# A change to a kernel

A Trainium2 kernel in raw Bass. Each change is traced through the code before it is run; then its result is given, and at the end why.

## The inputs

From the reference program:

~~~python
D_MODEL = 1024
BATCH = 1
SEQ = 1024
DEPTH = 1
CHUNK = 64
Q_BLOCK = 2 * CHUNK
N_META = 16
HEAD_DIM = 64
MIX_WIDTH = D_MODEL
ATTN_WIDTH = MIX_WIDTH // 2
CONV_WIDTH = MIX_WIDTH - ATTN_WIDTH
N_ATTN_HEADS = ATTN_WIDTH // HEAD_DIM
N_MIX_GROUPS = MIX_WIDTH // HEAD_DIM
CONV_K = 3
SPLIT_SIZES = (ATTN_WIDTH, ATTN_WIDTH, ATTN_WIDTH, N_ATTN_HEADS, CONV_WIDTH, CONV_WIDTH, CONV_WIDTH)
IN_WIDTH = sum(SPLIT_SIZES)
N_GROUPS = 4
EXPERTS_PER_GROUP = 8
N_EXPERTS = N_GROUPS * EXPERTS_PER_GROUP
TOP_K = 2
D_EXPERT = D_MODEL // 2
MOE_BLOCK = 128
EPS = 1e-6
kernel_name = "hymba_fox_shortconv_hmoe_block"
_drawn_inputs = setup_inputs
def setup_inputs(seed: int = 0) -> dict:
    key = jax.random.key(seed)
    ks = jax.random.split(key, 20)
    f32 = jnp.float32
    nrm = lambda k, shape, scale: jax.random.normal(k, shape, f32) * scale
    return {
        'x': nrm(ks[0], (BATCH, SEQ, D_MODEL), 1.0),
        'meta_tokens': nrm(ks[1], (N_META, D_MODEL), 1.0),
        'attn_norm': 1.0 + nrm(ks[2], (DEPTH, D_MODEL), 0.02),
        'w_in': nrm(ks[3], (DEPTH, D_MODEL, IN_WIDTH), D_MODEL ** -0.5),
        'b_forget': jax.random.uniform(ks[4], (DEPTH, N_ATTN_HEADS), f32, 1.0, 4.0),
        'conv_w': nrm(ks[5], (DEPTH, CONV_K, CONV_WIDTH), CONV_K ** -0.5),
        'mix_norm': 1.0 + nrm(ks[6], (DEPTH, MIX_WIDTH), 0.02),
        'w_out': nrm(ks[7], (DEPTH, MIX_WIDTH, D_MODEL), MIX_WIDTH ** -0.5),
        'ffn_norm': 1.0 + nrm(ks[8], (DEPTH, D_MODEL), 0.02),
        'w_router_group': nrm(ks[9], (DEPTH, D_MODEL, N_GROUPS), D_MODEL ** -0.5),
        'b_router_group': nrm(ks[10], (DEPTH, N_GROUPS), 0.01),
        'w_router_expert': nrm(ks[11], (DEPTH, D_MODEL, N_EXPERTS), D_MODEL ** -0.5),
        'b_router_expert': nrm(ks[12], (DEPTH, N_EXPERTS), 0.01),
        'w_gate': nrm(ks[13], (DEPTH, N_EXPERTS, D_MODEL, D_EXPERT), D_MODEL ** -0.5),
        'w_up': nrm(ks[14], (DEPTH, N_EXPERTS, D_MODEL, D_EXPERT), D_MODEL ** -0.5),
        'w_down': nrm(ks[15], (DEPTH, N_EXPERTS, D_EXPERT, D_MODEL), D_EXPERT ** -0.5),
        'final_norm': 1.0 + nrm(ks[16], (D_MODEL,), 0.02),
    }
def setup_inputs(seed=0):
    import zlib
    import numpy as np
    out = dict(_drawn_inputs(seed))
    spreads = {}
    factors = {'ffn_norm': 3.03, 'b_router_group': 6.559, 'b_router_expert': 6.368, 'final_norm': 2.858}
    for name, (base, spread) in spreads.items():
        noise = np.random.default_rng([zlib.crc32(name.encode()), seed]).standard_normal(out[name].shape)
        drawn = base * np.exp(spread * noise) if base else spread * noise
        out[name] = __import__('jax').numpy.asarray(drawn.astype(out[name].dtype))
    for name, factor in factors.items():
        out[name] = (out[name] * factor).astype(out[name].dtype)
    return out
~~~

## The kernel

This version passes the check below. Parts that the changes do not touch are left out, as marked.

~~~python
import concourse.bass as bass
from concourse import mybir
from contextlib import ExitStack
F32 = mybir.dt.float32
F32R = mybir.dt.float32r
BF16 = mybir.dt.bfloat16
I32 = mybir.dt.int32
ACT = mybir.ActivationFunctionType
ALU = mybir.AluOpType
AX = mybir.AxisListType
P = 128
SEQ, META, D = 1024, 16, 1024
L = SEQ + META
NT = SEQ // P
KD = D // P
# ... lines 16 to 23 left out
BLK = 96
OVB = 2 * SEQ // BLK // 2 * 2 + 2
NBLK = NE + OVB
UNITS, UNIT = 6, 2048
NB_LESS = SEQ // BLK
BANK = 512
CH = 348
LP = 3 * CH
CHUNKS = [(b * CH, CH) for b in range(3)]
# ... lines 33 to 44 left out
def wait_apart(eng, sem, value, passed):
    eng.wait_ge(sem, value)
    eng.sem_inc(passed, 1)
class Core:
    def __init__(self, nc, ctx):
        self.nc, self.ctx, self.scope, self.spent = nc, ctx, ctx, []
# ... lines 51 to 57 left out
    def ps(self, ctx, name, shape, dt=F32):
        return ctx.enter_context(self.nc.psum_tensor(name, shape, dt))
def constants(c, nc, begin):
    made = c.sem("const_made")
    steps = [
        (c.ident, 0.0), (c.maskneg, 0.0), (c.blkavg, 0.0), (c.tri, 1.0), (c.ones_bf, 1.0), (c.ident_bf, 0.0)]
    with nc.Block() as block:
# ... lines 65 to 81 left out
        def _(dve):
            dve.wait_ge(made, len(steps))
            nc.vector.memset(c.blkavg[0:HD, 0:HD], 1.0 / HD)
            nc.vector.memset(c.blkavg[HD:P, HD:P], 1.0 / HD)
            nc.vector.memset(c.eps[:], EPS)
def three_passes(nc, out, xh, xl, wh, wl, first, last):
    nc.tensor.matmul(out, xh, wh, start=first, stop=False)
    nc.tensor.matmul(out, xh, wl, start=False, stop=False)
    return nc.tensor.matmul(out, xl, wh, start=False, stop=last)
PASSES = 3 * KD
def project(nc, c, outs, wh, wl, cols, m=P, a=0, b=PASSES):
    for n_pass in range(a, b):
        k = n_pass // 3
        w, z = ((wh, c.zh), (wh, c.zl), (wl, c.zh))[n_pass % 3]
# ... lines 96 to 101 stand in the diff
    if i % 2:
        if len(groups[-1]) <= 2:
            groups[-1].append("meta")
        else:
            groups.append(["meta"])
    return groups
def mixers(c, nc, x, meta_tokens, attn_norm, w_in, b_forget, conv_w, mix_norm):
    GR = [tile_groups(i) for i in range(NT)] * 2
    STEPS = 2 * NT
    before = [sum(len(g) for g in GR[:s]) for s in range(STEPS + 1)]
# ... lines 112 to 116 left out
    WT = 6
    NEXT = WT
    cuts = [(0, 8, 12, 16, 20, PASSES)] + [(0, 5, 10, 15, 20, PASSES)] * 2
    filler = {5 * t + a: (3 + t, cuts[t][a], cuts[t][a + 1]) for t in range(3) for a in range(5)}
    filler.update({STEPS - 1: (NEXT, 0, 7), STEPS: (NEXT, 7, 16), STEPS + 1: (NEXT, 16, PASSES)})
    with ExitStack() as ctx:
        raw = [c.sb(ctx, f"a_raw{s}", [P, KD, P], F32) for s in range(2)]
        wh = [c.sb(ctx, f"a_wh{t}", [P, KD, P], F32R) for t in range(2)]
        wl = [c.sb(ctx, f"a_wl{t}", [P, KD, P], F32R) for t in range(2)]
        qs = c.sb(ctx, "a_qs", [P, 2, SEQ], F32R)
# ... lines 127 to 134 left out
        tp = [c.sb(ctx, f"a_tp{s}", [P, L], F32) for s in range(2)]
        meta_probs = c.sb(ctx, "a_meta_probs", [P, META], F32)
# ... lines 137 to 140 left out
        den = c.sb(ctx, "a_den", [P, STEPS], F32)
        rden = c.sb(ctx, "a_rden", [P, STEPS], F32)
        taps = c.sb(ctx, "v_taps", [P, TAPS * FT], F32)
        u = c.sb(ctx, "v_u", [P, LP], F32)
        cv = c.sb(ctx, "v_cv", [P, LP], F32)
        f_w, f_wh, f_wl = (c.sb(ctx, "f_" + n, [P, KD, HEADS], dt) for n, dt in (("w", F32), ("wh", F32R), ("wl", F32R)))
        f_bias = c.sb(ctx, "f_bias", [HEADS, 1], F32)
        f_y, f_mag, f_soft, f_log, f_cum, f_one = (b[0:HEADS, 0:L] for b in (u, cv, tp[0], o, tp[1], cb))
        F = {n: c.sem("f_" + n) for n in ("w_in", "w_hi", "w_lo", "multiplied", "y_done", "mag_done", "exp_done",
# ... lines 150 to 161 stand in the diff
        rows = [META] + [P] * NT
        starts = [0] + [META + t * P for t in range(NT)]
        xt = [c.mx[:, s, :] for s in range(3)]
        zt = [c.mx[:, 3 + s, :] for s in range(3)]
        gain = c.mx[:, 6, :]
        ss, ms, rs = (c.sb(ctx, "n_" + n, [P, PIECES], F32) for n in ("ss", "ms", "rs"))
        ring = [pt[:], po[:], pj[:, 2 * BANK:3 * BANK]]
        N = {n: c.sem("n_" + n) for n in ("gain_in", "squared", "logged", "rooted", "scaled", "turned", "hi", "lo", "mixg_in")}
        x_in = [c.sem(f"n_x_in{s}") for s in range(3)]
# ... lines 171 to 173 left out
        def load_first_weights(sp, t):
            col = (Q0, K0)[t]
            sp.dma_start(raw[t][:], w_in[0, :, col:col + P].rearrange("(k p) n -> p k n", p=P)).then_inc(raw_in[t], 16)
# ... lines 177 to 184 left out
        def banks(ps):
            return [ps[:, b * BANK:b * BANK + CH] for b in range(3)]
        def turned_half(n, h):
            return ring[(2 * n + h) % 3].rearrange("p (k t) -> p k t", t=P)[:, :, 0:rows[n]]
        def in_chunks(sb):
            return sb.rearrange("p (b n) -> p b n", n=CH)
        def by_chunk(ps):
            return ps.rearrange("p (b n) -> p b n", n=BANK)[:, :, 0:CH]
        halves = [pj[:, 0:BANK], pj[:, BANK:2 * BANK]]
        q_cols = [(META, BANK), (META + BANK, BANK)]
        OUTS = [halves, banks(s3), banks(pj), banks(pj), banks(pj), halves, halves]
        COLS = [q_cols, CHUNKS, CHUNKS, CHUNKS, CHUNKS, q_cols, q_cols]
# ... lines 197 to 199 left out
        def width(i):
            return META + P * (i + 1)
        def sides(final):
            cuts = (0, BANK, SEQ) if final else (0, SEQ)
            return list(enumerate(zip(cuts, cuts[1:])))
        with nc.Block() as block:
            @block.sync
            def _(sp):
                def load(i, t):
                    sp.wait_ge(S["split_lo"], i * WT + (t + 1))
                    col = (Q0, K0, V0, X0, C0, B0, Q0 + P, K0 + P)[t]
                    sp.dma_start(raw[t % 2][:], w_in[0, :, bass.ds(i * P + col, P)].rearrange("(k p) n -> p k n", p=P)
# ... lines 212 to 228 left out
                def pair(i, final):
                    def bias(h):
# ... lines 231 to 234 left out
                    bias(0)
                    for t in range(3, WT):
                        load(i, t)
                    bias(1)
                    for t in range(WT, WT + 2):
# ... lines 240 to 245 left out
            def _(pool):
                pool.wait_ge(S["blanks_made"], 7)
                rows = [c.xrows[r:r + HD, :] for r in range(0, (NE + 2) * BLK, HD)] + [c.yrows[r:r + HD, :] for r in range(NE * BLK, NBLK * BLK, HD)]
                for n, to in enumerate(rows):
                    if n % 5 == 0:
                        pool.wait_ge(S["projected"], 4 + n // 5)
                    pool.dma_start(to, kl[lower, 1, 0:D].bitcast(F32)).then_inc(c.rows_blanked, 16)
                pool.wait_ge(c.rows_blanked, 16 * len(rows))
            @block.scalar
            def _(act):
                nc.scalar.preload_act_table_set(LN_AND_EXP)
                nc.scalar.activation(ident_r[:], c.ident[:], ACT.Copy).then_inc(S["masks_made"], 1)
                nc.scalar.activation(mask_r[:], c.maskneg[:], ACT.Copy).then_inc(S["masks_made"], 1)
                def split_high(i, t):
                    act.wait_ge(raw_in[t % 2], i * (16 * WT // 2) + 16 * (t // 2 + 1))
                    act.wait_ge(S["projected"], i * WT + (t + 1))
                    nc.scalar.activation(wh[t % 2][:], raw[t % 2][:], ACT.Copy).then_inc(S["split_hi"], 1)
                def root(n):
# ... lines 264 to 270 left out
                    nc.scalar.activation(ms[0:m, at], ss[0:m, at], ACT.Ln, scale=1.0 / D, bias=c.eps[0:m, 0:1]
# ... lines 272 to 274 left out
                def turned_high(n):
                    for h in range(2):
                        act.wait_ge(N["turned"], 2 * n + h + 1)
                        nc.scalar.activation(c.zh[:, 4 * h:4 * h + 4, starts[n]:starts[n] + rows[n]],
                                             turned_half(n, h), ACT.Copy).then_inc(N["hi"], 1)
# ... lines 280 to 282 left out
                nc.scalar.activation(f_wh[:], f_w[:], ACT.Copy).then_inc(F["w_hi"], 1)
# ... lines 284 to 296 left out
                nc.scalar.activation(f_soft, f_mag, ACT.Ln, bias=1.0).then_inc(F["soft_done"], 1)
                def pair(i, final):
                    def split(t):
                        split_high(i, t)
                    def projected(t):
                        act.wait_ge(S["projected"], i * WT + (t + 3))
                    def softmax(s):
                        w = width(s % NT)
                        act.wait_ge(S["topped"], i * STEPS + (STEPS + s + 1))
                        nc.scalar.activation(tp[s % 2][:, 0:w], tp[s % 2][:, 0:w], ACT.Exp, bias=ntop[:, s:s + 1],
                                             accum_out=den[:, s:s + 1]).then_inc(S["probs"], 1)
                    projected(0)
                    nc.scalar.activation(qs[lower, 0, :], pj[lower, 0:SEQ], ACT.Copy, scale=HD ** -0.5)
                    nc.scalar.activation(qs[upper, 1, :], pj[upper, 0:SEQ], ACT.Copy, scale=HD ** -0.5).then_inc(S["q_hi"], 1)
                    split(2)
                    projected(1)
                    for h in range(2):
                        for to in (own_half[h], other_half[h]):
# ... lines 315 to 323 stand in the diff
                        f = own_half[h]
                        nc.scalar.activation(v2[:, 0:NT, h, f], vt[:, :, f], ACT.Copy)
                        last = nc.scalar.activation(v2[0:META, NT, h, f], s3[0:META, 2 * BANK + f.start:2 * BANK + f.stop],
                                                    ACT.Copy)
                    last.then_inc(S["v_hi"], 1)
                    split(4)
                    for s in range(STEPS + 2):
                        if s == 5:
                            projected(3)
                            nc.scalar.activation(in_chunks(cv[:]), by_chunk(pj[:]), ACT.Copy).then_inc(S["x_copied"], 1)
                            split(5)
                        if s >= 3 and s % 2 == 1:
# ... lines 336 to 338 left out
                            nc.scalar.activation(half[g % 2][own_half[h], :],
                                                 po[other_half[h], 0:2 * P],
                                                 ACT.Copy).then_inc(S["half_copied"], 1)
                        if s == 0:
                            softmax(0)
                        if 1 <= s <= STEPS:
# ... lines 345 to 347 left out
                            for a, group in enumerate(GR[r]):
                                n = before[r] + a
                                act.wait_ge(S["turned"], i * NGR + (n + 1))
                                cols = slice((r % 2) * P, (r % 2) * P + P)
                                tiles = [kt for kt in group if kt != "meta"]
                                if tiles:
                                    ins = nc.scalar.activation(
                                        pth[:, tiles[0]:tiles[-1] + 1, cols],
                                        pt[:, 0:len(tiles) * P].rearrange("p (t q) -> p t q", q=P), ACT.Copy)
                                if "meta" in group:
                                    at = len(tiles) * P
                                    ins = nc.scalar.activation(pth[0:META, NT, :], pt[0:META, at:at + 2 * P], ACT.Copy)
# ... lines 360 to 362 left out
                        if s == 10 and not final:
                            split(NEXT)
                        if s == STEPS - 1:
                            act.wait_ge(S["gated"], i + 1)
                            nc.scalar.activation(u[:, 0:SEQ], cv[:, 0:SEQ], ACT.Square).then_inc(S["c_squared"], 1)
                            if not final:
                                split(NEXT + 1)
                        if s == STEPS:
                            act.wait_ge(S["c_averaged"], i + 1)
                            nc.scalar.activation(u[:, 0:SEQ], s3[:, 0:SEQ], ACT.Ln, bias=c.eps[:, 0:1]).then_inc(S["c_ln"], 1)
                            act.wait_ge(S["c_ln"], i + 1)
                            nc.scalar.activation(u[:, 0:SEQ], u[:, 0:SEQ], ACT.Exp, scale=-0.5).then_inc(S["c_rooted"], 1)
                    for n, (a, b) in sides(final):
                        act.wait_ge(S["o_scaled"], i + (n + 1))
# ... lines 377 to 383 stand in the diff
                    pair(i, False)
                pair(PAIRS - 1, True)
            @block.vector
            def _(dve):
                chain = Chain(dve, S["own"])
                link = chain.link
                dve.sem_inc(S["split_lo"], 2)
                dve.sem_inc(S["topped"], STEPS)
                dve.sem_inc(S["o_added"], 1)
                def split_low(i, t):
                    dve.wait_ge(S["split_hi"], i * WT + (t + 1))
                    nc.vector.tensor_tensor(wl[t % 2][:], raw[t % 2][:], wh[t % 2][:].bitcast(F32),
                                            ALU.subtract).then_inc(S["split_lo"], 1)
                for blank in (kl[lower, 1, :], kl[upper, 0, :], v2[:, NT, :, :], pth[:, NT, :], ptl[:, NT, :]):
                    nc.vector.memset(blank.bitcast(F32), 0.0).then_inc(S["blanks_made"], 1)
                link(nc.vector.memset(f_one, 1.0))
                nc.vector.memset(c.zh[:, :, L:LP].bitcast(F32), 0.0).then_inc(S["blanks_made"], 1)
                nc.vector.memset(c.zl[:, :, L:LP].bitcast(F32), 0.0).then_inc(S["blanks_made"], 1)
# ... lines 402 to 427 left out
                for b, (at, n) in enumerate((at, min(n, L - at)) for at, n in CHUNKS):
                    last = nc.vector.tensor_scalar(f_y[:, at:at + n], s3[0:HEADS, b * BANK:b * BANK + n], f_bias[:, 0:1],
# ... lines 430 to 437 left out
                dve.wait_ge(S["blanks_made"], 7)
# ... lines 439 to 441 left out
                def pair(i, final):
                    def split(t):
                        split_low(i, t)
                    dve.wait_ge(S["q_hi"], i + 1)
                    nc.vector.scalar_tensor_tensor(out=qs[upper, 0, :], in0=pj[lower, 0:SEQ], scalar=HD ** -0.5,
                                                   in1=qs[lower, 0, :].bitcast(F32), op0=ALU.mult, op1=ALU.subtract)
                    nc.vector.scalar_tensor_tensor(out=qs[lower, 1, :], in0=pj[upper, 0:SEQ], scalar=HD ** -0.5,
                                                   in1=qs[upper, 1, :].bitcast(F32), op0=ALU.mult,
                                                   op1=ALU.subtract).then_inc(S["q_lo"], 1)
                    split(2)
                    dve.wait_ge(S["k_hi"], i + 1)
                    for h in range(2):
                        f = own_half[h]
                        last = nc.vector.tensor_tensor(in_chunks(kl[f, h, :]), by_chunk(s3[f, :]),
                                                       in_chunks(kh[f, h, :]).bitcast(F32), ALU.subtract)
                    last.then_inc(S["k_lo"], 1)
                    split(3)
                    dve.wait_ge(S["v_hi"], i + 1)
                    vt = s3[:, 0:SEQ].rearrange("p (t f) -> p t f", f=P)
                    for h in range(2):
                        f, g = own_half[h], other_half[h]
                        nc.vector.tensor_tensor(v2[:, 0:NT, h, g], vt[:, :, f], v2[:, 0:NT, h, f].bitcast(F32),
                                                ALU.subtract)
                        last = nc.vector.tensor_tensor(v2[0:META, NT, h, g],
# ... lines 466 to 472 stand in the diff
                            if s % 2 == 0:
                                nc.vector.tensor_copy(meta_probs[:], tp[0][:, 0:META]).then_inc(S["meta_kept"], 1)
                        if s < STEPS:
                            h, w = s // NT, width(s % NT)
                            dve.wait_ge(S["scored"], i * STEPS + (s + 1))
                            if s % NT == 0:
                                dve.wait_ge(S["cb_in"], i * 32 + (16 * h + 16))
                            if s % 2 == 0 and s >= 2:
                                dve.wait_ge(S["meta_kept"], i * NPV + s // 2)
                            dve.sem_inc(S["passed"], 1)
                            link(nc.vector.tensor_tensor_reduce(tp[s % 2][:, 0:w], s3[:, 0:w], cb[:, 0:w], 1.0, NEG,
# ... lines 484 to 489 stand in the diff
                            at = (g % (NPV // 2)) * 2 * P
                            dve.wait_ge(S["half_copied"], i * NPV + (g + 1))
                            nc.vector.tensor_tensor(o[f, at:at + 2 * P], po[f, 0:2 * P],
                                                    half[g % 2][f, :], ALU.add).then_inc(S["o_added"], 1)
                        if 1 <= s <= STEPS:
                            r = s - 1
                            for a, group in enumerate(GR[r]):
                                n = before[r] + a
                                dve.wait_ge(S["pt_hi"], i * NGR + (n + 1))
                                cols = slice((r % 2) * P, (r % 2) * P + P)
                                tiles = [kt for kt in group if kt != "meta"]
                                if tiles:
                                    kt = slice(tiles[0], tiles[-1] + 1)
                                    ins = nc.vector.tensor_tensor(
                                        ptl[:, kt, cols], pt[:, 0:len(tiles) * P].rearrange("p (t q) -> p t q", q=P),
                                        pth[:, kt, cols].bitcast(F32), ALU.subtract)
                                if "meta" in group:
                                    at = len(tiles) * P
                                    ins = nc.vector.tensor_tensor(ptl[0:META, NT, :], pt[0:META, at:at + 2 * P],
                                                                  pth[0:META, NT, :].bitcast(F32), ALU.subtract)
                                ins.then_inc(S["pt_lo"], 1)
                        if s == 6:
                            split(5)
                        if s == 9:
                            dve.wait_ge(S["x_copied"], i + 1)
                            dve.wait_ge(S["projected"], i * WT + 7)
                            nc.vector.tensor_tensor(in_chunks(u[:]), in_chunks(cv[:]), by_chunk(pj[:]),
                                                    ALU.mult).then_inc(S["u_done"], 1)
                        if s in (10, 11, 12):
                            t = s - 10
                            src = u[:, META - (TAPS - 1) + t:META - (TAPS - 1) + t + SEQ]
                            w = taps[:, bass.ds(i + t * FT, 1)]
                            if t == 0:
                                dve.wait_ge(S["u_done"], i + 1)
                                link(nc.vector.tensor_scalar(cv[:, 0:SEQ], src, w, None, ALU.mult))
                            else:
                                link(nc.vector.scalar_tensor_tensor(out=cv[:, 0:SEQ], in0=src, scalar=w,
                                                                    in1=cv[:, 0:SEQ], op0=ALU.mult, op1=ALU.add))
                        if s == 13 and not final:
                            split(NEXT)
                        if s == STEPS - 2:
                            dve.wait_ge(S["projected"], i * WT + 8)
                            nc.vector.tensor_tensor(cv[:, 0:SEQ], cv[:, 0:SEQ], pj[:, 0:SEQ], ALU.mult).then_inc(S["gated"], 1)
                        if s == STEPS:
# ... lines 534 to 536 left out
                            nc.vector.tensor_copy(tp[0][:, 0:SEQ].rearrange("p (t h f) -> p t h f", t=NT, h=2),
                                                  rden[:].rearrange("p (h t o) -> p t h o", h=2, o=1).to_broadcast(
                                                      [P, NT, 2, HD])).then_inc(S["rden_done"], 1)
                            if not final:
                                split(NEXT + 1)
                    def mix(value, root, col, a=0, b=SEQ):
                        return nc.vector.scalar_tensor_tensor(
                            out=c.mx[:, bass.ds(i + col, 1), a:b].rearrange("p o t -> p (o t)"), in0=value[:, a:b],
                            scalar=c.mixg[:, bass.ds(i + col, 1)], in1=root[:, a:b], op0=ALU.mult, op1=ALU.mult)
                    dve.wait_ge(S["spread"], i + 1)
                    dve.wait_ge(S["o_added"], i * NPV + (NPV + 1))
                    ins = nc.vector.tensor_tensor(o[:, 0:BANK], o[:, 0:BANK], s3[:, 2 * BANK:3 * BANK], ALU.mult)
                    if final:
                        ins.then_inc(S["o_scaled"], 1)
                    nc.vector.tensor_tensor(o[:, BANK:SEQ], o[:, BANK:SEQ], pt[:], ALU.mult).then_inc(S["o_scaled"], 1)
                    dve.wait_ge(S["c_rooted"], i + 1)
                    link(mix(cv, u, PAIRS))
                    for n, (a, b) in sides(final):
                        dve.wait_ge(S["rooted"], i + (n + 1))
                        mix(o, tp[1], 0, a, b).then_inc(S["mixed"], 1)
# ... lines 557 to 562 left out
            def _(pe):
                pe.sem_inc(S["projected"], 2)
                def scores(s):
                    h, q = s // NT, s % NT
                    ps, w = s3, width(q)
                    pieces = [(a, min(BANK, w - a)) for a in range(0, w, BANK)]
                    for at, n in pieces:
                        for k in (kh, kl):
                            mm = nc.tensor.matmul(ps[:, at:at + n], qs[:, h, q * P:(q + 1) * P], k[:, h, at:at + n],
                                                  start=k is kh, stop=k is kl)
                        a = max(at, w - P)
                        if a < at + n:
                            mm = nc.tensor.matmul(ps[:, a:at + n], ident_r[:], mask_r[:, a - (w - P):at + n - (w - P)],
                                                  start=False, stop=True, skip_group_check=True)
                    mm.then_inc(S["scored"], 1)
                def tile(i, t, a=0, b=PASSES):
                    if a == 0:
                        pe.wait_ge(S["split_lo"], i * WT + (t + 3))
                    mm = project(nc, c, OUTS[t], wh[t % 2], wl[t % 2], COLS[t], a=a, b=b)
                    if b == PASSES:
                        mm.then_inc(S["projected"], 1)
                pe.wait_ge(S["masks_made"], 2)
                pe.wait_ge(S["blanks_made"], 7)
                def turn(n):
                    m = rows[n]
                    pe.wait_ge(N["scaled"], n + 1)
                    for h in range(2):
                        if 2 * n + h >= 3:
                            pe.wait_ge(N["lo"], 2 * n + h - 2)
                        for k in range(4):
                            mm = nc.tensor.transpose(turned_half(n, h)[:, k, :], zt[n % 3][0:m, (4 * h + k) * P:(4 * h + k + 1) * P],
                                                     c.ident[0:m, 0:m])
                        mm.then_inc(N["turned"], 1)
                def forget(b, lo=0, hi=PASSES):
                    return project(nc, c, [s3[0:HEADS, b * BANK:b * BANK + CH]], f_wh, f_wl, [CHUNKS[b]], HEADS, lo, hi)
                def first_q(b, lo=0, hi=PASSES):
                    return project(nc, c, [halves[b]], wh[0], wl[0], [q_cols[b]], a=lo, b=hi)
                for n in range(PIECES):
                    turn(n)
# ... lines 602 to 605 left out
                    if n == 5:
                        forget(0, 12, PASSES)
                        pe.wait_ge(S["split_lo"], 3)
                        pe.wait_ge(N["lo"], 2 * 5)
                    if 5 <= n <= 7:
                        first_q(0, 8 * (n - 5), 8 * (n - 4))
                pe.wait_ge(N["lo"], 2 * 7)
                forget(1)
                pe.wait_ge(N["lo"], 2 * PIECES)
                forget(2).then_inc(F["multiplied"], 1)
# ... lines 616 to 624 stand in the diff
                            return [None] * 3
# ... lines 626 to 646 stand in the diff
                        parts = filler_parts(s)
                        if s == 0:
                            fill(parts[0])
                            pe.wait_ge(S["v_lo"], i + 1)
                        if s < STEPS:
                            if s >= 1:
                                pe.wait_ge(S["topped"], i * STEPS + (STEPS + s))
                            scores(s)
                        if s >= 1:
                            fill(parts[0])
                        if s >= 3 and s % 2 == 1:
# ... lines 658 to 661 left out
                            out = po[:, 0:2 * P]
# ... lines 663 to 671 left out
                        if 1 <= s <= STEPS:
                            r = s - 1
                            pe.wait_ge(S["probs"], i * STEPS + (r + 1))
                            for a, group in enumerate(GR[r]):
# ... lines 676 to 679 left out
                                for kt in group:
                                    if kt == "meta":
                                        pe.wait_ge(S["meta_kept"], i * NPV + (r + 1) // 2)
                                        for b, probs in enumerate((meta_probs[:], tp[1][:, 0:META])):
                                            mm = nc.tensor.transpose(pt[0:META, at + b * P:at + (b + 1) * P],
                                                                     probs, c.ident[:])
                                    else:
                                        mm = nc.tensor.transpose(pt[:, at:at + P],
                                                                 tp[r % 2][:, META + kt * P:META + (kt + 1) * P],
                                                                 c.ident[:])
                                    at += P
                                mm.then_inc(S["turned"], 1)
                                fill(parts[1 + a] if a < 2 else None)
                        elif s > STEPS:
                            pe.wait_ge(S["rden_done"], i + 1)
                            pe.wait_ge(S["pt_lo"], i * NGR + NGR)
                            for t in range(NT):
                                out = s3[:, 2 * BANK + t * P:2 * BANK + (t + 1) * P] if t < NT // 2 else \
                                    pt[:, (t - NT // 2) * P:(t - NT // 2 + 1) * P]
                                mm = nc.tensor.transpose(out, tp[0][:, t * P:(t + 1) * P], c.ident[:])
                            mm.then_inc(S["spread"], 1)
                            fill(parts[1])
                            fill(parts[2])
                        else:
                            fill(parts[1])
                            fill(parts[2])
# ... lines 706 to 716 stand in the diff
def output_projection(c, nc, x, w_out, ffn_norm, w_rg, b_rg, w_re, b_re, w_gate, w_up, w_down):
    NR = NG + NE
    SLOTS = 4
    TOP = float(NE * BLK)
    with ExitStack() as ctx:
        raw = [c.raw[s // 2][:, s % 2 * D:(s % 2 + 1) * D] for s in range(SLOTS)]
        wh = c.sb(ctx, "o_wh", [P, KD, D], F32R)
        wl = c.sb(ctx, "o_wl", [P, KD, D], F32R)
# ... lines 725 to 747 left out
        both = f("both", [P, NT, NE], BF16)
        ph = [c.ps(ctx, f"o_ph{s}", [P, D]) for s in range(2)]
        pz = c.ps(ctx, "o_pz", [P, D])
        pl = c.ps(ctx, "o_pl", [P, BANK])
        pr = c.ps(ctx, "o_pr", [P, BANK])
        S = {n: c.sem("o_" + n) for n in ("w_hi", "w_lo", "m_hi", "m_lo", "multiplied", "h2_done", "squared", "logged", "rooted",
                                          "z2_done", "turned", "t_copied", "logits", "logits_out", "made", "marked",
                                          "ranked", "placed", "weighed", "gained", "own")}
# ... lines 756 to 767 left out
        with nc.Block() as block:
            @block.sync
            def _(sp):
# ... lines 771 to 787 left out
                for t in range(NT):
# ... lines 789 to 793 left out
                    if t == 0:
                        sp.wait_ge(S["w_lo"], KD)
                        for e, kind, j in [(0, 0, 2), (0, 1, 3), (0, 2, 4), (0, 3, 5), (1, 0, 0), (1, 1, 1)]:
                            to, src = unit(c.raw[j], kind, e, w_gate, w_up, w_down)
                            sp.dma_start(to, src).then_inc(c.raw_in[j], 16)
# ... lines 799 to 817 left out
            def _(act):
                def mix_high(t):
                    if t >= 2:
                        act.wait_ge(S["multiplied"], 2 * t - 2)
                    nc.scalar.activation(mh[t % 2][:], mix_tile(t), ACT.Copy).then_inc(S["m_hi"], 1)
                def weigh(t):
                    act.wait_ge(S["marked"], t + 1)
                    nc.scalar.activation(gexp[:, t, :], c.logits[:, t, 0:NG], ACT.Exp, bias=ngmax[:, t:t + 1],
# ... lines 826 to 828 left out
                for k in range(KD):
                    act.wait_ge(raw_in[k % SLOTS], 16 * (k // SLOTS + 1))
                    nc.scalar.activation(wh[:, k, :], raw[k % SLOTS], ACT.Copy).then_inc(S["w_hi"], 1)
                    if k == 3:
                        mix_high(1)
                for t in range(NT):
# ... lines 835 to 840 left out
                    nc.scalar.activation(ms[:, at], ss[:, at], ACT.Ln, scale=1.0 / D, bias=c.eps[:, 0:1]).then_inc(S["logged"], 1)
# ... lines 842 to 846 left out
                    nc.scalar.activation(z2t[t % 2][:], pz[:], ACT.Copy).then_inc(S["t_copied"], 1)
# ... lines 848 to 851 left out
            def _(dve):
                link = Chain(dve, S["own"]).link
# ... lines 854 to 899 left out
                for k in range(KD):
                    dve.wait_ge(S["w_hi"], k + 1)
                    V.tensor_tensor(wl[:, k, :], raw[k % SLOTS], wh[:, k, :].bitcast(F32), ALU.subtract).then_inc(S["w_lo"], 1)
# ... lines 903 to 937 left out
            def _(pe):
                def product(t, k, b):
                    n = slice(b * BANK, (b + 1) * BANK)
                    return three_passes(nc, ph[t % 2][:, n], mh[t % 2][:, k, :], ml[t % 2][:, k, :], wh[:, k, n], wl[:, k, n],
# ... lines 942 to 947 left out
                def products(t, b, ks):
                    for k in ks:
                        mm = product(t, k, b)
                    if k == KD - 1:
                        mm.then_inc(S["multiplied"], 1)
# ... lines 953 to 957 left out
                for t in range(NT):
                    ahead = t + 1 < NT
                    if ahead:
# ... lines 961 to 970 left out
                    for k in range(KD):
                        pe.wait_ge(S["h2_done"], 2 * t + k // 4 + 1)
                        mm = nc.tensor.transpose(pz[:, k * P:(k + 1) * P], mix_tile(t)[:, k, :], c.ident[:])
                    mm.then_inc(S["turned"], 1)
                    if ahead:
# ... lines 976 to 983 left out
                    for k in range(KD):
                        mm = nc.tensor.matmul(pl[:, t % 2 * P:t % 2 * P + NR], z2t[t % 2][:, k * P:(k + 1) * P], wrg[:, k, :],
                                              start=k == 0, stop=k == KD - 1)
                    mm.then_inc(S["logits"], 1)
                    if ahead:
# ... lines 989 to 995 left out
def experts(c, nc, ctx, tag, pairs, block0, w_gate, w_up, w_down):
    dynamic = pairs is None
    RING = 4
    raw = c.raw
    if not dynamic:
        wh = [c.sb(ctx, f"{tag}_wh{s}", [P, UNIT], F32R) for s in range(RING)]
        wl = [c.sb(ctx, f"{tag}_wl{s}", [P, UNIT], F32R) for s in range(RING)]
# ... lines 1003 to 1011 left out
        pg = c.ps(ctx, tag + "_pg", [BLK, BANK])
        pu = c.ps(ctx, tag + "_pu", [BLK, BANK])
        px = c.ps(ctx, tag + "_px", [P, D])
        phid = c.ps(ctx, tag + "_phid", [P, BANK])
        py = c.ps(ctx, tag + "_py", [BLK, D])
        p_tot = c.ps(ctx, tag + "_p_tot", [P, BANK])
        c.shared = wh, wl, xg, xh, xl, ids, act_g, hid, hh, hl, ys, pg, pu, px, phid, py, p_tot
    else:
        wh, wl, xg, xh, xl, ids, act_g, hid, hh, hl, ys, pg, pu, px, phid, py, p_tot = c.shared
    f = lambda name, shape, dt=F32: c.sb(ctx, tag + "_" + name, shape, dt)
    over, onee, pairs_f, fits = f("over", [P, NE, NB_LESS]), f("onee", [P, NE]), f("pairs_f", [P, 1]), f("fits", [P, OVB // 2 + 1])
    if dynamic:
        NB = OVB + 1
# ... lines 1025 to 1038 left out
        p_lane, p_tile = px[:, 0:BANK], px[:, BANK:2 * BANK]
    S = {n: c.sem(f"{tag}_{n}") for n in ("w_hi", "w_lo", "unit_used", "x_turned", "x_hi", "x_lo",
                                          "silu_done", "h_done", "h_turned", "h_hi", "h_lo",
                                          "y_copied", "ids_ready", "counted", "made", "placed", "collected", "listed", "ended", "own", "passed")}
# ... lines 1043 to 1049 left out
    def banks4(ap):
        return ap.rearrange("p (b n) -> p b n", n=BANK)[:, :, 0:4 * BLK]
    FIRST, INNER, CLOSING = (2, 0, -4)
    GATE, UP, DOWN = (0, 1), (2, 3), (4, 5)
# ... lines 1054 to 1085 left out
    def split(N, j):
        return N * UNITS + (UNITS + j + 1)
# ... lines 1088 to 1091 left out
    def block_sp(sp):
# ... lines 1093 to 1096 left out
        def step(i, u, N, shift):
# ... lines 1098 to 1107 left out
            for kind in kinds(shift):
# ... lines 1109 to 1111 left out
                if not (shift == FIRST or (isinstance(N, int) and N == 1 and j < 2)):
                    sp.wait_ge(S["w_lo"], split(N, j - UNITS))
                to, src = unit(raw[j], kind, behind if kind in DOWN else e, w_gate, w_up, w_down)
                sp.dma_start(to, src).then_inc(raw_in[j], 16)
        rounds(sp, step, lists)
    def block_pool(pool):
        def gather(slot, column, n):
            nc.gpsimd.tensor_copy(ids[slot][:], row_tokens[:, column]).then_inc(S["ids_ready"], 1)
            wait_apart(pool, S["ids_ready"], n, S["passed"])
# ... lines 1121 to 1142 left out
    def block_act(act):
        def high(N, u, j):
# ... lines 1145 to 1147 left out
            nc.scalar.activation(wh[s][:], raw[j][:], ACT.Copy).then_inc(S["w_hi"], 1)
        def x_high(N, u):
            act.wait_ge(S["x_turned"], N + 2)
            nc.scalar.activation(tiles4(xh[u][:]), banks4(px[:]), ACT.Copy).then_inc(S["x_hi"], 1)
        def y_out(i, u, k, down):
            act.wait_ge(S["unit_used"], down)
            act.wait_ge(stored[u], i * 16 + 16)
            nc.scalar.activation(ys[u][:], py[:], ACT.Copy).then_inc(S["y_copied"], 1)
            act.wait_ge(S["y_copied"], k + 2)
            act.dma_start(c.yrows[bass.ds(k * BLK + block0 * BLK, BLK), :], ys[u][:]).then_inc(stored[u], 16)
        def step(i, u, N, shift):
# ... lines 1159 to 1178 left out
            if shift != FIRST:
# ... lines 1180 to 1182 left out
                nc.scalar.activation(hh[:], phid[:, 0:DE // P * BLK], ACT.Copy).then_inc(S["h_hi"], 1)
            if shift == CLOSING:
                y_out(i - 1, 1, N - 1, used(N, DOWN[1], shift))
                if dynamic:
                    for u in range(2):
                        wait_apart(act, stored[u], i * 16 + 16, S["passed"])
# ... lines 1189 to 1191 left out
    def block_dve(dve):
# ... lines 1193 to 1199 left out
        link = Chain(dve, S["own"]).link
# ... lines 1201 to 1258 left out
        def low(N, u, j):
            s = (UNITS * u + j) % RING
            dve.wait_ge(S["w_hi"], N * UNITS + (j + 1))
            nc.vector.tensor_tensor(wl[s][:], raw[j][:], wh[s][:].bitcast(F32), ALU.subtract).then_inc(S["w_lo"], 1)
# ... lines 1263 to 1291 left out
    def block_pe(pe):
# ... lines 1293 to 1296 left out
        def turn_x(k, slot, arrived):
            pe.wait_ge(gathered[slot], arrived)
            pe.wait_ge(S["x_lo"], k + 1)
            for t in range(KD):
                at = t // 4 * BANK + t % 4 * BLK
                mm = nc.tensor.transpose(px[:, at:at + BLK], xg[slot][:, t * P:(t + 1) * P], c.ident[0:BLK, 0:BLK])
            mm.then_inc(S["x_turned"], 1)
        def into_hidden(N, u, out, both, shift):
            for kind in both:
                s = (UNITS * u + kind + shift) % RING
                pe.wait_ge(S["w_lo"], split(N, kind + shift))
                for b in range(4):
                    k = (kind % 2) * 4 + b
                    n = slice(b * DE, (b + 1) * DE)
                    mm = three_passes(nc, out[:], xh[u][:, k * BLK:(k + 1) * BLK], xl[u][:, k * BLK:(k + 1) * BLK],
                                      wh[s][:, n], wl[s][:, n], k == 0, k == KD - 1)
                mm.then_inc(S["unit_used"], 1)
        def lists(pe):
            pe.wait_ge(S["placed"], 1)
            for out, values in ((p_lane, token_lane), (p_tile, token_tile)):
                for n in range(2 * NT):
                    mm = nc.tensor.matmul(out[0:BLK, 0:NB], in_row[:, n, :], values[:, n, :], start=n == 0,
                                          stop=n == 2 * NT - 1)
            mm.then_inc(S["collected"], 1)
            pe.wait_ge(S["listed"], 1)
        def step(i, u, N, shift):
# ... lines 1323 to 1330 left out
            if shift != FIRST:
                pe.wait_ge(S["h_done"], N + 1)
                pe.wait_ge(S["h_lo"], N)
                for t in range(DE // P):
                    mm = nc.tensor.transpose(phid[:, t * BLK:(t + 1) * BLK], hid[:, t * P:(t + 1) * P],
                                             c.ident[0:BLK, 0:BLK])
                mm.then_inc(S["h_turned"], 1)
# ... lines 1338 to 1340 left out
            if shift != FIRST:
                pe.wait_ge(S["h_lo"], N + 1)
                pe.wait_ge(S["y_copied"], N)
                for kind in DOWN:
                    s = (UNITS * u + kind + shift) % RING
                    pe.wait_ge(S["w_lo"], split(N, kind + shift))
                    for b in range(2):
                        k = (kind - 4) * 2 + b
                        for half in range(2):
                            n = slice(b * D + half * BANK, b * D + (half + 1) * BANK)
                            mm = three_passes(nc, py[:, half * BANK:(half + 1) * BANK], hh[:, k * BLK:(k + 1) * BLK],
                                              hl[:, k * BLK:(k + 1) * BLK], wh[s][:, n], wl[s][:, n], k == 0, k == 3)
                    mm.then_inc(S["unit_used"], 1)
        rounds(pe, step, lists)
    return block_sp, block_pool, block_act, block_dve, block_pe
def combine(c, nc, ctx, final_norm, out):
# ... lines 1357 to 1361 left out
    ph = [c.ps(ctx, f"e_ph{s}", [P, D]) for s in range(NT // 2)]
    S = {n: c.sem("e_" + n) for n in ("gain_in", "added", "summed", "squared", "logged", "rooted", "done", "diagonal", "multiplied")}
# ... lines 1364 to 1376 left out
    def sum_sp(sp):
        sp.dma_start(c.final_gain[:], final_norm[:].partition_broadcast(P)).then_inc(S["gain_in"], 16)
        for t in range(NT):
            sp.wait_ge(S["done"], t + 1)
# ... lines 1381 to 1383 left out
    def sum_act(act):
        nc.scalar.preload_act_table_set(LN_AND_EXP)
        for t in range(NT):
# ... lines 1387 to 1392 left out
            nc.scalar.activation(ms[:, at], ss[:, at], ACT.Ln, scale=1.0 / D, bias=c.eps[:, 0:1]).then_inc(S["logged"], 1)
            act.wait_ge(S["logged"], t + 1)
            nc.scalar.activation(rs[:, at], ms[:, at], ACT.Exp, scale=-0.5).then_inc(S["rooted"], 1)
    def sum_dve(dve):
        def finish(t):
            dve.wait_ge(S["rooted"], t + 1)
            nc.vector.scalar_tensor_tensor(out=res[t % RES][:], in0=total[t], scalar=rs[:, t:t + 1], in1=c.final_gain[:],
                                           op0=ALU.mult, op1=ALU.mult).then_inc(S["done"], 1)
# ... lines 1401 to 1418 left out
    def sum_pe(pe):
        def add(t, b, left, right, j):
            n = slice(b * BANK, (b + 1) * BANK)
# ... lines 1422 to 1427 left out
        for t in range(0, NT, 2):
            for j in range(2):
                pe.wait_ge(y_in[t][j], 16)
                pe.wait_ge(S["diagonal"], t + j + 1)
                for b in range(2):
                    mm = add(t, b, diag[t + j], y[t][j][:, b * BANK:(b + 1) * BANK], 1 + j)
            mm.then_inc(S["multiplied"], 1)
    return sum_sp, sum_pool, sum_act, sum_dve, sum_pe
def program(nc, x, meta_tokens, attn_norm, w_in, b_forget, conv_w, mix_norm, w_out, ffn_norm, w_router_group,
            b_router_group, w_router_expert, b_router_expert, w_gate, w_up, w_down, final_norm, out):
    with ExitStack() as ctx:
# ... lines 1439 to 1442 left out
        c.blkavg = c.sb(ctx, "blkavg", [P, P], F32)
# ... lines 1444 to 1446 left out
        c.eps = c.sb(ctx, "eps", [P, 1], F32)
        c.mx = c.sb(ctx, "mx", [P, KD, SEQ], F32)
# ... lines 1449 to 1462 left out
        c.z2rows = nc.dram_tensor("z2rows", [SEQ, D], F32, kind="Internal").ap()
# ... lines 1464 to 1525 left out
~~~

## The check

Each version is built for the chip and then run in the instruction-level simulator with its race detector on. The run must end, and the outputs must be finite and agree with the reference within bounds. A version can fail by a data race, a semaphore race, a deadlock, NaN or inf, wrong values, a read of memory that it has not written, or a refusal by the build. The simulator fills memory that was never written with NaN and refuses most reads of bytes that still belong to an earlier tile. The race detector takes semaphore waits and drains, with what follows from them, as order. Queue order serves between TensorE's matmuls and transposes, except in the row-tile case below; on another engine it does not order a compute instruction's write after an earlier compute instruction's read, whatever the distance. It also counts as data races, when nothing orders them, two engines on one PSUM bank and 32-partition quadrant, reads included; two matmuls from different row tiles of one tiling mode into one bank and quadrant; and two Pool instructions in which different Q7 cores both read or both write the same 16 partitions, the cores being counted from each operand's start partition. A wait on an engine's compute instruction covers its earlier compute instructions. Most reads of SBUF or PSUM bytes last written under another tensor's name are refused, padding included.

## Change 1, to the kernel above

~~~diff
--- before.py
+++ after.py
@@ -96,6 +96,9 @@
         for out, (at, n) in zip(outs, cols):
             mm = nc.tensor.matmul(out, w[:, k, 0:m], z[:, k, at:at + n], start=n_pass == 0, stop=n_pass == PASSES - 1)
     return mm
+def project_by_chunk(nc, c, outs, wh, wl, cols, turn):
+    project(nc, c, outs, wh, wl, cols, b=turn)
+    return [project(nc, c, [out], wh, wl, [col], a=turn) for out, col in zip(outs, cols)]
 def tile_groups(i):
     full = list(range(i + 1))
     groups = [full[a:a + 4] for a in range(0, i + 1, 4)]
@@ -150,12 +153,12 @@
                                           "soft_done", "log_done", "cum_done", "stored")}
         s3 = c.ps(ctx, "a_s3", [P, 3 * BANK])
         pj = c.ps(ctx, "a_pj", [P, 3 * BANK])
-        pt = c.ps(ctx, "a_pt", [P, BANK])
-        po = c.ps(ctx, "a_po", [P, BANK])
+        pt_po = c.ps(ctx, "a_pt_po", [P, 2 * BANK])
+        pt, po = pt_po[:, 0:BANK], pt_po[:, BANK:2 * BANK]
         names = ("split_hi", "split_lo", "projected", "q_hi", "q_lo", "k_hi", "k_lo", "v_copied", "v_turned", "v_hi",
                  "v_lo", "scored", "topped", "probs", "turned", "pt_hi", "pt_lo", "pv_done", "half_copied", "o_added",
                  "rden_done", "spread", "meta_kept", "o_scaled", "squared", "averaged", "rooted", "mixed", "cb_in", "taps_in",
-                 "x_copied", "u_done", "gated", "c_squared", "c_averaged", "c_rooted", "c_ln", "o_ln", "masks_made", "blanks_made", "own", "passed")
+                 "x_copied", "u_done", "gated", "c_squared", "c_averaged", "c_rooted", "c_ln", "o_ln", "masks_made", "blanks_made", "v_chunks", "own", "passed")
         S = {n: c.sem("a_" + n) for n in names}
         raw_in = [c.sem(f"a_raw_in{s}") for s in range(2)]
         PIECES = 1 + NT
@@ -315,9 +318,14 @@
                             last = nc.scalar.activation(in_chunks(kh[to, h, :]), by_chunk(s3[own_half[h], :]), ACT.Copy)
                     last.then_inc(S["k_hi"], 1)
                     split(3)
-                    projected(2)
                     act.wait_ge(S["mixed"], i + 1)
-                    nc.scalar.activation(in_chunks(o[:]), by_chunk(pj[:]), ACT.Copy).then_inc(S["v_copied"], 1)
+                    for b in range(3):
+                        if b < 2:
+                            act.wait_ge(S["v_chunks"], i * 2 + (b + 1))
+                        else:
+                            projected(2)
+                        nc.scalar.activation(o[:, b * CH:(b + 1) * CH], pj[:, b * BANK:b * BANK + CH], ACT.Copy
+                                             ).then_inc(S["v_copied"], 1)
                     act.wait_ge(S["v_turned"], i + 1)
                     vt = s3[:, 0:SEQ].rearrange("p (t f) -> p t f", f=P)
                     for h in range(2):
@@ -377,7 +385,7 @@
                         nc.scalar.activation(tp[0][:, a:b], o[:, a:b], ACT.Square).then_inc(S["squared"], 1)
                     for n, (a, b) in sides(final):
                         act.wait_ge(S["averaged"], i + (n + 1))
-                        nc.scalar.activation(tp[1][:, a:b], s3[:, a:b], ACT.Ln, bias=c.eps[:, 0:1]).then_inc(S["o_ln"], 1)
+                        nc.scalar.activation(tp[1][:, a:b], pt_po[:, a:b], ACT.Ln, bias=c.eps[:, 0:1]).then_inc(S["o_ln"], 1)
                         act.wait_ge(S["o_ln"], i + (n + 1))
                         nc.scalar.activation(tp[1][:, a:b], tp[1][:, a:b], ACT.Exp, scale=-0.5).then_inc(S["rooted"], 1)
                 with act.Fori(0, PAIRS - 1) as i:
@@ -466,7 +474,6 @@
                                                        s3[0:META, 2 * BANK + f.start:2 * BANK + f.stop],
                                                        v2[0:META, NT, h, f].bitcast(F32), ALU.subtract)
                     last.then_inc(S["v_lo"], 1)
-                    split(4)
                     for s in range(STEPS + 2):
                         if s >= 2 and s <= STEPS:
                             dve.wait_ge(S["turned"], i * NGR + before[s - 1])
@@ -484,6 +491,8 @@
                                                                 ALU.add, ALU.max, top[:, s:s + 1]))
                             nc.vector.tensor_scalar(ntop[:, s:s + 1], top[:, s:s + 1], -1.0, None,
                                                     ALU.mult).then_inc(S["topped"], 1)
+                        if s == 0:
+                            split(4)
                         if s >= 3 and s % 2 == 1:
                             g = (s - 3) // 2
                             f = own_half[g // (NPV // 2)]
@@ -616,9 +625,9 @@
                 first_q(1).then_inc(S["projected"], 1)
                 pe.wait_ge(F["y_done"], 1)
                 def pair(i, final):
-                    def average(sq, done, a=0, b=SEQ):
+                    def average(to, sq, done, a=0, b=SEQ):
                         for at in range(a, b, BANK):
-                            mm = nc.tensor.matmul(s3[:, at:at + BANK], c.blkavg[:], sq[:, at:at + BANK], start=True, stop=True)
+                            mm = nc.tensor.matmul(to[:, at:at + BANK], c.blkavg[:], sq[:, at:at + BANK], start=True, stop=True)
                         mm.then_inc(S[done], 1)
                     def filler_parts(s):
                         if s not in filler or (final and filler[s][0] == NEXT):
@@ -626,21 +635,28 @@
                         t, a, b = filler[s]
                         n = len(GR[s - 1]) if 1 <= s <= STEPS else 1
                         ahead = 0 if a == 0 and s >= 1 else 1
-                        cuts = [a, b, b, b] if s == 0 else [a, a + ahead, a + 3, b] if n >= 2 else [a, a + 2 * ahead, b, b]
+                        cuts = [a, b - 2, b, b] if s == 0 else [a, a, a + 3, b] if n >= 2 else [a, a + 2 * ahead, b, b]
                         return [(t, x, y) if x < y else None for x, y in zip(cuts, cuts[1:])]
                     def fill(part):
                         if part:
                             t, a, b = part
                             if a == 0:
-                                pe.wait_ge(S[("v_copied", "x_copied", "u_done", "gated")[t - 3]], i + 1)
+                                if t == 3:
+                                    pe.wait_ge(S["v_copied"], i * 3 + 3)
+                                else:
+                                    pe.wait_ge(S[("x_copied", "u_done", "gated")[t - 4]], i + 1)
                             tile(i, t, a, b)
-                    pe.wait_ge(S["o_ln"], i)
                     tile(i, 1)
                     pe.wait_ge(S["q_lo"], i + 1)
-                    tile(i, 2)
-                    for name in ("v_copied", "k_lo"):
-                        pe.wait_ge(S[name], i + 1)
+                    pe.wait_ge(S["split_lo"], i * WT + 5)
+                    for b, mm in enumerate(project_by_chunk(nc, c, OUTS[2], wh[0], wl[0], COLS[2], PASSES - 6)):
+                        mm.then_inc(S["v_chunks" if b < 2 else "projected"], 1)
+                    pe.wait_ge(S["k_lo"], i + 1)
+                    whole = (2 * CH - META) // P
+                    pe.wait_ge(S["v_copied"], i * 3 + 2)
                     for t in range(NT):
+                        if t == whole:
+                            pe.wait_ge(S["v_copied"], i * 3 + 3)
                         nc.tensor.transpose(s3[:, t * P:(t + 1) * P], o[:, META + t * P:META + (t + 1) * P], c.ident[:])
                     nc.tensor.transpose(s3[0:META, 2 * BANK:2 * BANK + P], o[:, 0:META], c.ident[:]).then_inc(S["v_turned"], 1)
                     for s in range(STEPS + 2):
@@ -706,11 +722,11 @@
                         if s == STEPS:
                             pe.wait_ge(S["topped"], i * STEPS + (STEPS + STEPS))
                             pe.wait_ge(S["c_squared"], i + 1)
-                            average(u, "c_averaged")
+                            average(s3, u, "c_averaged")
                     pe.wait_ge(S["c_ln"], i + 1)
                     for n, (a, b) in sides(final):
                         pe.wait_ge(S["squared"], i + (n + 1))
-                        average(tp[0], "averaged", a, b)
+                        average(pt_po, tp[0], "averaged", a, b)
                 with pe.Fori(0, PAIRS - 1) as i:
                     pair(i, False)
                 pair(PAIRS - 1, True)
~~~

### Trace

Step 1. The hunks in order.
- `project_by_chunk` is new: passes 0 to `turn` go over all outputs together, then the rest runs one output at a time.
- `pt` and `po` become halves of one tensor `pt_po`, [P, 1024] fp32. Semaphore `v_chunks` is added.
- ACT: the V copy from `pj` to `o` is split in three, each incrementing `v_copied`.
- ACT: the Ln over the attention averages reads `pt_po[:, a:b]`, not `s3[:, a:b]`.
- DVE: `split(4)` moves from before the step loop to s == 0, after `topped`.
- PE: `average` takes a destination.
- PE: the filler cuts change, and `fill` waits `v_copied` at i*3+3 for tile 3.
- PE: `pe.wait_ge(S["o_ln"], i)` is removed, tile 2 is chunked, and the V transposes wait at i*3+2 and then i*3+3.
- PE: the c average goes to `s3`, the o average to `pt_po`.

Step 2. Space and slicing. `s3` takes 3 banks, `pj` 3 and `pt_po` 2, which makes 8 banks, the same as before. `pt_po[:, 0:BANK]` is bank 0 of the tensor and `[:, BANK:2*BANK]` is bank 1. Later uses such as `pt[:]`, `pt[0:META, ...]` and `po[:, 0:2 * P]` slice those views in range. The Ln reads at most 1024 columns.

Step 3. Chunked tile 2. PE waits `q_lo` i+1, so both ACT and DVE have finished reading Q from `pj`. It also waits `split_lo` i*WT+5, the value `tile(i, 2)` used (t+3 = 5). With `PASSES` = 24 the joint part is passes 0..17, with start at pass 0 in each of three banks. Passes 18..23 then run per bank, with stop at 23. Each bank still gets 24 passes in one order, and its single start opens its own bank. Increments: chunk 0 and chunk 1 give `v_chunks` 2i+1 and 2i+2, chunk 2 gives `projected`. The ACT waits are 2i+1, 2i+2 and `projected(2)` = i*WT+5, so the counts match. While ACT reads bank 0, PE writes banks 1 and 2 only.

Step 4. Could the V transposes read `o` too early? `whole` = (696-16)//128 = 5. Tiles t = 0..4 read up to column 16+640 = 656, inside the first two copies (696 columns), and `v_copied` 3i+2 covers them. Tile 5 reads 656..783 and waits 3i+3. The META transpose reads columns 0..15. The `s3` destination is free after `k_lo` i+1, since DVE's K subtraction follows ACT's K copies. Each `v_copied` wait is met by ACT's increments alone.

Step 5. Filler. At s = 0, (3, 0, 8) is cut into (3,0,6) and (3,6,8), both run. The first waits `v_copied` 3i+3, so `pj` is free. For steps with two or more groups, [a, a, a+3, b] gives an empty part 0, then a..a+3 and a+3..b. Where a == 0 the wait stands in whichever part begins at 0. No pass is lost or repeated.

Step 6. DVE's moved `split(4)`. Can step 0 hang on it? DVE needs `scored` i*16+1. PE reaches `scores(0)` after the tile 3 filler, which wants `split_lo` i*WT+6, given by `split(3)`, and after `v_lo`. Neither needs `split(4)`. Tile 4 starts at filler s = 5, after DVE has done step 0. There is no cycle.

Step 7. The removed `o_ln` wait. It protected `s3` from `tile(i, 1)` while ACT's Ln read it. That Ln now reads `pt_po`. The remaining `s3` readers of the previous pair are the c Ln (PE waits `c_ln`) and DVE's multiply by `s3[:, 2 * BANK:3 * BANK]`, covered through `o_scaled` and `squared`. The next writes to `pt` and `po` come after PE's wait on `q_lo` i+1. That needs `q_hi`, which ACT issues after the previous Ln; a wait on an engine's compute instruction covers its earlier compute instructions. This closes.

Step 8. The new destination in the looped pairs. `sides(False)` is one side (0, 1024). DVE runs `o[:, 0:BANK]` times `s3` with no increment, then `nc.vector.tensor_tensor(o[:, BANK:SEQ], o[:, BANK:SEQ], pt[:], ALU.mult).then_inc(S["o_scaled"], 1)`. ACT waits `o_scaled` i+1, squares and increments `squared`; PE waits `squared` i+1 and only then writes `pt_po`. DVE's read of `pt` is covered. For `po`, DVE waited `o_added` i*NPV+NPV+1 before these multiplies, and its adds follow ACT's half copies. That is ordered too.

Step 9. The same in the final pair, i = PAIRS-1. `sides(True)` gives (0, 512) and (512, 1024). Here `if final: ins.then_inc(S["o_scaled"], 1)` makes `o_scaled` reach i+1 after the first multiply, which reads `s3` bank 2. The second multiply, reading all of `pt`, brings it to i+2.
ACT, side 0: waits `o_scaled` i+1, squares `o[:, 0:512]` into `tp[0]`, and `squared` becomes i+1.
PE: waits `c_ln` i+1 and `squared` i+1, then `average(pt_po, tp[0], "averaged", 0, 512)` writes `pt_po[:, 0:512]`. Those columns are exactly `pt`.
Is DVE's second multiply ordered before this write? The wait on `squared` i+1 reaches back only to `o_scaled` i+1, the first multiply. A wait on a compute instruction covers earlier compute instructions, not the next one.

Step 10. Any other edge from that multiply to PE? `c_ln` is issued by ACT before its first `o_scaled` wait, and its inputs come from `c_averaged`, not from this multiply. `spread` runs from PE to DVE, the other direction. `o_scaled` i+2 is waited only by ACT before the second Square, whose `squared` i+2 PE waits after the first average. No filler runs in the final pair for `NEXT`. The edge is missing. Before the change the same average wrote `s3` bank 0 while DVE read `s3` bank 2 and `pt`, which are separate banks.

Step 11. What the overlap means. All 128 partitions of one bank are written by TensorE while VectorE may still read them, at the same bytes. The Trainium skill's PSUM page says hardware does not arbitrate this and raises a collision for TensorE writes against VectorE reads of one bank and quadrant. The second multiply covers 512 PSUM columns, while ACT squares 512 columns in about the same time, so an actual overlap or a wrong value is possible but depends on timing. The missing order does not.

Step 12. Rest of the final pair: ACT's Ln on side 0 comes after its wait on `o_scaled` i+2, so it does not meet DVE in `pt`. PE's side 1 average writes the `po` bank while ACT may read `pt`, a different bank.

Step 13. Weighing. The chunked V copy, the fillers, the moved split and the looped pairs all close. The one fault is the final pair's first half average overwriting `pt` with no order after DVE's `o[:, BANK:SEQ]` multiply. It is unordered on every schedule, so the race detector should report it before any value comparison. Wrong values are only a timing-dependent second. The forecast is a data race.

Verdict before the run: it fails with a data race (chance of passing: 4 in 100).

### Result

The version failed with a data race.

~~~text
PsumBankConflict: PSUM bank conflict (core 0): PE WRITE(a_pt_po) and the earlier DVE READ(a_pt_po) both use PSUM bank 6, partitions 0-31, and nothing orders them: the earlier instruction is DVE instruction #526 and engine PE is only synchronized with DVE instructions through #525.
Prior Instruction I-1701 : DVE TensorTensor out=[dt.float32@a_o_set+512:[[1044, 128], [1, 512]]] in=[dt.float32@a_o_set+512:[[1044, 128], [1, 512]], dt.float32@a_pt_po_set:[[1024, 128], [1, 512]]] op=AluOpType.mult  update:S[a_o_scaled]++1
Current Instruction I-3592 :  PE Matmult wait:S[a_squared]>=4 out=[dt.float32@a_pt_po_set:[[1024, 128], [1, 512]]] in=[dt.float32@a_tp0_set:[[1040, 128], [1, 512]], dt.float32@blkavg_set:[[128, 128], [1, 128]]] start_tensor_calc=True stop_tensor_calc=True tile_size=(128, 128) tile_position=(0, 0)  update:S[a_averaged]++1
~~~

## Trying a fix

Step 9 found it: PE's `S[a_squared]>=4` is `squared` i+1 with i = 3, reaching DVE #525, the first multiply. DVE #526 reads `pt`, bank 6, and brings `a_o_scaled` to 5. PE must wait for that count before the side 0 average.

~~~diff
--- before.py
+++ after.py
@@ -725,4 +725,6 @@
                             average(s3, u, "c_averaged")
                     pe.wait_ge(S["c_ln"], i + 1)
+                    if final:
+                        pe.wait_ge(S["o_scaled"], i + 2)
                     for n, (a, b) in sides(final):
                         pe.wait_ge(S["squared"], i + (n + 1))
~~~

The wait for `o_scaled` at 5 covers both multiplies before PE writes `pt`. They need only `spread` and `o_added`, whose PE work comes earlier, so no cycle forms. Looped pairs have one increment and stay covered by `squared`. The second half writes the other bank, after DVE's adds. The remaining risk is a hidden fault in the chunked V copy or the fillers, whose counts and order close on the printed lines. Chance of passing: 91 in 100.

The patched version passed the check.

The pass confirms that waiting for `o_scaled` i+2 gives PE the missing order; on a chip the patched version was not run. It cures the fault: the order is real and is added in the final pair alone. It gives up the overlap of the side 0 average with DVE's second multiply, which sharing the `pt` bank rules out anyway. The rest of the change stays, and no other printed place needs the same wait.

## Why change 1 failed

The rule that decides the case stands in the check's text: a wait on an engine's compute instruction covers its earlier compute instructions, and so not the one after it. Before the change the same average wrote `s3` bank 0. The first multiply was ordered before it through `squared`, and the second read only `pt`, another bank, so it needed no order.

A chip could be harmed too, as step 11 says. Whether the two accesses overlap in time was not run.

The trace in hindsight. The forecast was right. Steps 9 and 10 decided it, and both hold. Step 11's "in about the same time" is an estimate that the result does not settle, since the message shows missing order and no timed overlap. The first run stopped at this fault, but the patched version keeps the chunked V copy, the fillers, the moved `split(4)` and the removed `o_ln` wait. Its pass settles what the check could object to in those, which steps 3 to 8 closed; it does not settle the chip. The trace named no second independent fault, and the patched version's run showed none.

To carry over. When a write moves to a PSUM bank that another engine uses, find that engine's last earlier access to the bank and quadrant, and check that the waits before the write, directly or through other engines, reach that instruction or a later one. Where a sequence is split in one trip and whole in another, check both.
